# Moving the GELU of the picked experts' hidden values ahead of the DRAM round trip

A Trainium2 kernel in raw Bass, reviewed for correctness before it was run.

## The reference

~~~python
import jax, jax.numpy as jnp
from jax import lax
import numpy as np
D_MODEL = 1024
BATCH = 1
SEQ = 512
DEPTH = 2
DEC_BATCH = 8
DEC_SEQ = 1
PAST_LEN = 4096
PAGE_SIZE = 128
D_MIX = 2 * D_MODEL
CONV_WIDTH = 4
CHUNK = 64
NORM_EPS = 1e-6
SSD_WIDTH = D_MIX // 2
SSD_HEAD_DIM = 64
SSD_HEADS = SSD_WIDTH // SSD_HEAD_DIM
SSD_GROUPS = 2
SSD_HPG = SSD_HEADS // SSD_GROUPS
SSD_STATE = 128
SSD_CONV_DIM = SSD_WIDTH + 2 * SSD_GROUPS * SSD_STATE
RET_WIDTH = D_MIX // 4
RET_HEADS = 4
RET_HEAD_DIM = RET_WIDTH // RET_HEADS
ROPE_BASE = 10000.0
LRU_WIDTH = D_MIX // 4
LRU_BLOCKS = 8
LRU_BLOCK_DIM = LRU_WIDTH // LRU_BLOCKS
LRU_C = 8.0
IN_WIDTH = SSD_WIDTH + SSD_CONV_DIM + SSD_HEADS + 4 * RET_WIDTH + 2 * LRU_WIDTH
PEER_KEYS = 128
PEER_EXPERTS = PEER_KEYS * PEER_KEYS
PEER_HEADS = 8
PEER_TOPK = 16
PEER_QUERY_DIM = 256
PEER_HALF = PEER_QUERY_DIM // 2
PEER_TOKEN_BLOCK = 256
kernel_name = 'hymba_ssd_retnet_rglru_peer_step'
def rmsnorm(x, w=None):
    xf = x.astype(jnp.float32)
    xf = xf * lax.rsqrt(jnp.mean(xf * xf, axis=-1, keepdims=True) + NORM_EPS)
    if w is not None:
        xf = xf * w.astype(jnp.float32)
    return xf
def causal_conv(x, buf, w, b):
    l = x.shape[1]
    xp = jnp.concatenate([buf.astype(x.dtype), x], axis=1)
    y = b.astype(x.dtype)
    for tap in range(CONV_WIDTH):
        y = y + xp[:, tap:tap + l] * w[tap]
    return y, xp[:, l:]
def rotary(x, pos):
    half = x.shape[-1] // 2
    inv = ROPE_BASE ** (-jnp.arange(half, dtype=jnp.float32) / half)
    ang = pos.astype(jnp.float32)[:, None] * inv[None, :]
    cos = jnp.cos(ang)[None, :, None, :]
    sin = jnp.sin(ang)[None, :, None, :]
    x1 = x[..., :half].astype(jnp.float32)
    x2 = x[..., half:].astype(jnp.float32)
    return jnp.concatenate([x1 * cos - x2 * sin, x1 * sin + x2 * cos], axis=-1).astype(x.dtype)
def pad_seq(a, pad):
    return jnp.pad(a, [(0, 0), (0, pad)] + [(0, 0)] * (a.ndim - 2))
def chunked_scan(q, k, v, log_a, s0):
    b, l = q.shape[:2]
    c = min(CHUNK, l)
    nc = -(-l // c)
    pad = nc * c - l
    q, k, v, log_a = (pad_seq(a, pad) for a in (q, k, v, log_a))
    split = lambda a: a.reshape((b, nc, c) + a.shape[2:])
    q, k, v = split(q), split(k), split(v)
    cum = jnp.cumsum(split(log_a.astype(jnp.float32)), axis=2)
    causal = jnp.tril(jnp.ones((c, c), bool))[None, None, :, :, None, None]
    seg = cum[:, :, :, None] - cum[:, :, None, :]
    decay = jnp.exp(jnp.where(causal, seg, -jnp.inf))
    scores = jnp.einsum('bzign,bzjgn->bzijg', q, k)
    y_intra = jnp.einsum('bzijgr,bzjgrp->bzigrp', scores[..., None] * decay, v)
    to_end = jnp.exp(cum[:, :, -1:] - cum)
    chunk_states = jnp.einsum('bzjgn,bzjgrp->bzgrnp', k, v * to_end[..., None])
    chunk_decay = jnp.exp(cum[:, :, -1])
    def carry(s, inp):
        cs, cd = inp
        return s * cd[..., None, None] + cs, s
    s_final, s_in = lax.scan(carry, s0.astype(jnp.float32),
                             (jnp.moveaxis(chunk_states, 1, 0), jnp.moveaxis(chunk_decay, 1, 0)))
    s_in = jnp.moveaxis(s_in, 0, 1)
    y_inter = jnp.einsum('bzign,bzgrnp->bzigrp', q, s_in) * jnp.exp(cum)[..., None]
    y = (y_intra + y_inter).reshape((b, nc * c) + v.shape[3:])[:, :l]
    return y, s_final
def ssd_group(z, xbc, dt, s0, buf, conv_w, conv_b, dt_bias, a_log, d_skip, norm_w):
    b, l, _ = z.shape
    xbc, new_buf = causal_conv(xbc, buf, conv_w, conv_b)
    xbc = jax.nn.silu(xbc)
    xs = xbc[..., :SSD_WIDTH].reshape(b, l, SSD_GROUPS, SSD_HPG, SSD_HEAD_DIM)
    bm = xbc[..., SSD_WIDTH:SSD_WIDTH + SSD_GROUPS * SSD_STATE].reshape(b, l, SSD_GROUPS, SSD_STATE)
    cm = xbc[..., SSD_WIDTH + SSD_GROUPS * SSD_STATE:].reshape(b, l, SSD_GROUPS, SSD_STATE)
    dt = jax.nn.softplus(dt.astype(jnp.float32) + dt_bias.astype(jnp.float32)).reshape(b, l, SSD_GROUPS, SSD_HPG)
    log_a = -dt * jnp.exp(a_log.astype(jnp.float32)).reshape(SSD_GROUPS, SSD_HPG)
    y, s = chunked_scan(cm, bm, xs * dt[..., None], log_a,
                        s0.reshape(b, SSD_GROUPS, SSD_HPG, SSD_STATE, SSD_HEAD_DIM))
    y = y + d_skip.astype(jnp.float32).reshape(SSD_GROUPS, SSD_HPG, 1) * xs
    y = rmsnorm(y.reshape(b, l, SSD_WIDTH) * jax.nn.silu(z.astype(jnp.float32)), norm_w)
    return y, s.reshape(b, SSD_HEADS, SSD_STATE, SSD_HEAD_DIM), new_buf
def retention_group(q, k, v, g, s0, pos):
    b, l, _ = q.shape
    q = rotary(q.reshape(b, l, RET_HEADS, RET_HEAD_DIM), pos)
    k = rotary(k.reshape(b, l, RET_HEADS, RET_HEAD_DIM), pos) * (RET_HEAD_DIM ** -0.5)
    v = v.reshape(b, l, RET_HEADS, 1, RET_HEAD_DIM)
    log_gamma = jnp.log(1.0 - jnp.exp2(-5.0 - jnp.arange(RET_HEADS, dtype=jnp.float32)))
    log_a = jnp.broadcast_to(log_gamma[:, None], (b, l, RET_HEADS, 1))
    y, s = chunked_scan(q, k, v, log_a, s0.reshape(b, RET_HEADS, 1, RET_HEAD_DIM, RET_HEAD_DIM))
    y = rmsnorm(y[:, :, :, 0]).reshape(b, l, RET_WIDTH) * jax.nn.silu(g.astype(jnp.float32))
    return y, s.reshape(b, RET_HEADS, RET_HEAD_DIM, RET_HEAD_DIM)
def lru_combine(left, right):
    a_l, b_l = left
    a_r, b_r = right
    return a_l * a_r, a_r * b_l + b_r
def rglru_group(gate, xr, h0, buf, conv_w, conv_b, wa, ba, wi, bi, lam):
    b, l, _ = xr.shape
    xr, new_buf = causal_conv(xr, buf, conv_w, conv_b)
    xb = xr.reshape(b, l, LRU_BLOCKS, LRU_BLOCK_DIM)
    r = jax.nn.sigmoid(jnp.einsum('blhi,hij->blhj', xb, wa).reshape(b, l, LRU_WIDTH) + ba).astype(jnp.float32)
    i = jax.nn.sigmoid(jnp.einsum('blhi,hij->blhj', xb, wi).reshape(b, l, LRU_WIDTH) + bi).astype(jnp.float32)
    log_a = -LRU_C * r * jax.nn.softplus(-lam.astype(jnp.float32))
    u = jnp.sqrt(-jnp.expm1(2.0 * log_a)) * (i * xr.astype(jnp.float32))
    a_cum, h = lax.associative_scan(lru_combine, (jnp.exp(log_a), u), axis=1)
    h = h + a_cum * h0.astype(jnp.float32)[:, None]
    y = h * jax.nn.gelu(gate.astype(jnp.float32), approximate=False)
    return y, h[:, -1], new_buf
def peer_ffn(x, wq, keys, u_tab, v_tab):
    b, l, d = x.shape
    t = b * l
    tb = min(PEER_TOKEN_BLOCK, t)
    nb = -(-t // tb)
    xt = jnp.pad(x.reshape(t, d), ((0, nb * tb - t), (0, 0))).reshape(nb, tb, d)
    def block(xb):
        q = (xb @ wq).reshape(tb, PEER_HEADS, 2, PEER_HALF)
        s = jnp.einsum('thcn,hckn->thck', q, keys).astype(jnp.float32)
        s_top, i_top = lax.top_k(s, PEER_TOPK)
        cand = s_top[:, :, 0, :, None] + s_top[:, :, 1, None, :]
        cidx = i_top[:, :, 0, :, None] * PEER_KEYS + i_top[:, :, 1, None, :]
        sc, sel = lax.top_k(cand.reshape(tb, PEER_HEADS, PEER_TOPK * PEER_TOPK), PEER_TOPK)
        idx = jnp.take_along_axis(cidx.reshape(tb, PEER_HEADS, PEER_TOPK * PEER_TOPK), sel, axis=-1)
        gate = jax.nn.softmax(sc, axis=-1).reshape(tb, PEER_HEADS * PEER_TOPK)
        idx = idx.reshape(tb, PEER_HEADS * PEER_TOPK)
        act = jax.nn.gelu(jnp.einsum('td,ted->te', xb, u_tab[idx]).astype(jnp.float32), approximate=False)
        return jnp.einsum('te,ted->td', (gate * act).astype(xb.dtype), v_tab[idx])
    y = lax.map(block, xt).reshape(nb * tb, d)[:t]
    return y.reshape(b, l, d)
def layer(x, pos, state, w):
    (n1, w_in, scw, scb, dtb, alog, dsk, snw, lcw, lcb, wa, ba, wi, bi, lam,
     w_out, n2, wq, keys, u_tab, v_tab) = w
    ssd_s, ssd_buf, ret_s, lru_h, lru_buf = state
    h = rmsnorm(x, n1).astype(x.dtype)
    sizes = [SSD_WIDTH, SSD_CONV_DIM, SSD_HEADS, RET_WIDTH, RET_WIDTH, RET_WIDTH, RET_WIDTH, LRU_WIDTH]
    z, xbc, dt, q, k, vr, g, gate, xr = jnp.split(h @ w_in, np.cumsum(sizes).tolist(), axis=-1)
    y_ssd, ssd_s, ssd_buf = ssd_group(z, xbc, dt, ssd_s, ssd_buf, scw, scb, dtb, alog, dsk, snw)
    y_ret, ret_s = retention_group(q, k, vr, g, ret_s, pos)
    y_lru, lru_h, lru_buf = rglru_group(gate, xr, lru_h, lru_buf, lcw, lcb, wa, ba, wi, bi, lam)
    mix = jnp.concatenate([y_ssd, y_ret, y_lru], axis=-1).astype(x.dtype)
    x = x + mix @ w_out
    x = x + peer_ffn(rmsnorm(x, n2).astype(x.dtype), wq, keys, u_tab, v_tab)
    new_state = tuple(s.astype(x.dtype) for s in (ssd_s, ssd_buf, ret_s, lru_h, lru_buf))
    return x, new_state
def setup_inputs(seed: int = 0) -> dict:
    key = jax.random.key(seed)
    ks = iter(jax.random.split(key, 40))
    nrm = lambda shape, scale: jax.random.normal(next(ks), shape, jnp.float32) * scale
    gain = lambda shape: 1.0 + nrm(shape, 0.01)
    dt0 = jnp.exp(jax.random.uniform(next(ks), (DEPTH, SSD_HEADS), jnp.float32, np.log(1e-3), np.log(1e-1)))
    a0 = jax.random.uniform(next(ks), (DEPTH, LRU_WIDTH), jnp.float32, 0.9, 0.999) ** (1.0 / LRU_C)
    return {
        'x_prompt': nrm((BATCH, SEQ, D_MODEL), 1.0),
        'x_sample': nrm((DEC_BATCH, DEC_SEQ, D_MODEL), 1.0),
        'state_ssd': nrm((DEPTH, DEC_BATCH, SSD_HEADS, SSD_STATE, SSD_HEAD_DIM), 0.5),
        'state_ssd_conv': nrm((DEPTH, DEC_BATCH, CONV_WIDTH - 1, SSD_CONV_DIM), 1.0),
        'state_ret': nrm((DEPTH, DEC_BATCH, RET_HEADS, RET_HEAD_DIM, RET_HEAD_DIM), 1.0),
        'state_lru': nrm((DEPTH, DEC_BATCH, LRU_WIDTH), 1.0),
        'state_lru_conv': nrm((DEPTH, DEC_BATCH, CONV_WIDTH - 1, LRU_WIDTH), 1.0),
        'norm1_w': gain((DEPTH, D_MODEL)),
        'w_in': nrm((DEPTH, D_MODEL, IN_WIDTH), D_MODEL ** -0.5),
        'ssd_conv_w': nrm((DEPTH, CONV_WIDTH, SSD_CONV_DIM), CONV_WIDTH ** -0.5),
        'ssd_conv_b': nrm((DEPTH, SSD_CONV_DIM), 0.01),
        'ssd_dt_bias': dt0 + jnp.log(-jnp.expm1(-dt0)),
        'ssd_a_log': jnp.log(jax.random.uniform(next(ks), (DEPTH, SSD_HEADS), jnp.float32, 1.0, 16.0)),
        'ssd_d': gain((DEPTH, SSD_HEADS)),
        'ssd_norm_w': gain((DEPTH, SSD_WIDTH)),
        'lru_conv_w': nrm((DEPTH, CONV_WIDTH, LRU_WIDTH), CONV_WIDTH ** -0.5),
        'lru_conv_b': nrm((DEPTH, LRU_WIDTH), 0.01),
        'lru_wa': nrm((DEPTH, LRU_BLOCKS, LRU_BLOCK_DIM, LRU_BLOCK_DIM), LRU_BLOCK_DIM ** -0.5),
        'lru_ba': nrm((DEPTH, LRU_WIDTH), 0.01),
        'lru_wi': nrm((DEPTH, LRU_BLOCKS, LRU_BLOCK_DIM, LRU_BLOCK_DIM), LRU_BLOCK_DIM ** -0.5),
        'lru_bi': nrm((DEPTH, LRU_WIDTH), 0.01),
        'lru_lambda': jnp.log(a0) - jnp.log1p(-a0),
        'w_out': nrm((DEPTH, D_MIX, D_MODEL), D_MIX ** -0.5),
        'norm2_w': gain((DEPTH, D_MODEL)),
        'peer_wq': nrm((DEPTH, D_MODEL, PEER_HEADS * PEER_QUERY_DIM), D_MODEL ** -0.5),
        'peer_keys': nrm((DEPTH, PEER_HEADS, 2, PEER_KEYS, PEER_HALF), PEER_HALF ** -0.5),
        'peer_u': nrm((DEPTH, PEER_EXPERTS, D_MODEL), D_MODEL ** -0.5),
        'peer_v': nrm((DEPTH, PEER_EXPERTS, D_MODEL), PEER_HEADS ** -0.5),
        'final_norm_w': gain((D_MODEL,)),
    }
def reference(x_prompt, x_sample, state_ssd, state_ssd_conv, state_ret, state_lru, state_lru_conv,
              norm1_w, w_in, ssd_conv_w, ssd_conv_b, ssd_dt_bias, ssd_a_log, ssd_d, ssd_norm_w,
              lru_conv_w, lru_conv_b, lru_wa, lru_ba, lru_wi, lru_bi, lru_lambda, w_out,
              norm2_w, peer_wq, peer_keys, peer_u, peer_v, final_norm_w):
    bp, lp, _ = x_prompt.shape
    act_dtype = x_prompt.dtype
    pos_p = jnp.arange(lp)
    pos_s = PAST_LEN + jnp.arange(x_sample.shape[1])
    zero_state = (jnp.zeros((bp, SSD_HEADS, SSD_STATE, SSD_HEAD_DIM), act_dtype),
                  jnp.zeros((bp, CONV_WIDTH - 1, SSD_CONV_DIM), act_dtype),
                  jnp.zeros((bp, RET_HEADS, RET_HEAD_DIM, RET_HEAD_DIM), act_dtype),
                  jnp.zeros((bp, LRU_WIDTH), act_dtype),
                  jnp.zeros((bp, CONV_WIDTH - 1, LRU_WIDTH), act_dtype))
    hp, hs = x_prompt, x_sample
    new_p, new_s = [], []
    for i in range(DEPTH):
        w = (norm1_w[i], w_in[i], ssd_conv_w[i], ssd_conv_b[i], ssd_dt_bias[i], ssd_a_log[i], ssd_d[i],
             ssd_norm_w[i], lru_conv_w[i], lru_conv_b[i], lru_wa[i], lru_ba[i], lru_wi[i], lru_bi[i],
             lru_lambda[i], w_out[i], norm2_w[i], peer_wq[i], peer_keys[i], peer_u[i], peer_v[i])
        hp, st_p = layer(hp, pos_p, zero_state, w)
        hs, st_s = layer(hs, pos_s, (state_ssd[i], state_ssd_conv[i], state_ret[i], state_lru[i],
                                     state_lru_conv[i]), w)
        new_p.append(st_p)
        new_s.append(st_s)
    y_prompt = rmsnorm(hp, final_norm_w).astype(act_dtype)
    y_sample = rmsnorm(hs, final_norm_w).astype(x_sample.dtype)
    stk = lambda states, j: jnp.stack([s[j] for s in states])
    return (y_prompt, y_sample,
            stk(new_p, 0), stk(new_p, 1), stk(new_p, 2), stk(new_p, 3), stk(new_p, 4),
            stk(new_s, 0), stk(new_s, 1), stk(new_s, 2), stk(new_s, 3), stk(new_s, 4))
_drawn_inputs = setup_inputs
def setup_inputs(seed=0):
    import zlib
    import numpy as np
    out = dict(_drawn_inputs(seed))
    spreads = {}
    factors = {'ssd_d': 3.237, 'lru_ba': 8.0, 'lru_bi': 6.641, 'final_norm_w': 5.481}
    for name, (base, spread) in spreads.items():
        noise = np.random.default_rng([zlib.crc32(name.encode()), seed]).standard_normal(out[name].shape)
        drawn = base * np.exp(spread * noise) if base else spread * noise
        out[name] = __import__('jax').numpy.asarray(drawn.astype(out[name].dtype))
    for name, factor in factors.items():
        out[name] = (out[name] * factor).astype(out[name].dtype)
    return out
~~~

## The kernel before

This version passed the check below.

Parts that the change does not touch are left out, as marked.

~~~python
from contextlib import ExitStack
import numpy as np
import concourse.bass as bass
from concourse import mybir
F32 = mybir.dt.float32
U32 = mybir.dt.uint32
ACT = mybir.ActivationFunctionType
ALU = mybir.AluOpType
AX = mybir.AxisListType
DEPTH, D, SEQ, NS = 2, 1024, 512, 8
T = SEQ + NS
HALF = T // 2
PAST = 4096
EPS = 1e-6
KT = D // 128
H_SSD, P_SSD, N_SSD = 16, 64, 128
H_RET, D_RET = 4, 128
KEYS, H_PEER, TOPK = 128, 8, 16
HC = 2 * H_PEER
SLOTS = H_PEER * TOPK
CH = 128
NCH = SEQ // CH
XBC, XR, KV, Q, Z, G, GATE = 0, 12, 16, 24, 28, 36, 40
NT = 44
Y_SSD, Y_RET, MIX = 16, 24, 28
UNITS = NT + 16 + 16
RING = 4
TILES_L = 1 + NT + 8 + 16
GRP = 4
NG = KEYS // GRP
EARLY = 1
PICKED, DENSE = 256, T - 256
NB, BT = 6, DENSE // 6
QUADS = BT // 4
NQ = NB * QUADS
AB = 24
BLOCKS = [(PICKED + 88 * i, 88) for i in range(3)] + [(128 * i, 128) for i in range(2)]
NBLK, ND = len(BLOCKS), 3
TT = 128
SG = 8
NSG = 2 * SLOTS // SG
NROW = 8
EXPERTS = KEYS * KEYS
TILES_1 = NG * GRP
SCORES_AT = {2: 1, 19: 2, 35: 3, 50: 4}
TURN_AT = {18: 0, 34: 1, 49: 2}
TAKE_AT = {9: 1, 24: 2, 39: 3, 54: 4}
EXP_AT = {14: 0, 29: 1, 45: 2, 60: 3, 75: 4}
QUADS_FROM = 86
def quads_after(i):
    return range(max(i - QUADS_FROM, 0) * 2, min(max(i + 1 - QUADS_FROM, 0) * 2, NQ))
ROWS_AT = 18
def sums_due(n):
    return NSG if n == NG - 1 else max(0, min(NSG, int((28.7 * (n + 1) - 16.0) / 26.8)))
C_N1, C_N2, C_CW, C_CB, C_D, C_NW, C_BA, C_BI, C_LAM, NCOL = 0, 8, 16, 80, 96, 104, 112, 116, 120, 124
K_COS, K_SIN, K_PERM, K_ID, K_MASK, K_DM, K_GAM, K_TE, K_IOTA, K_ONE, K_FW, NCST = np.cumsum(
    [0, T, T, 128, 128, 128, 4 * CH, 4 * CH, 4, 128, 128, 8]).tolist()
CHEAD = 16
GAMMA_CH = [float((1.0 - 2.0 ** (-5 - h)) ** CH) for h in range(H_RET)]
GAMMA = [float(1.0 - 2.0 ** (-5 - h)) for h in range(H_RET)]
SCALE = D_RET ** -0.5
def decoder_step(nc, x, w, wdt, keys, u_tab, v_tab, cols, heads, cbuf, h0, wblk, s_ssd, s_ret, cst, gates, early,
                 y, o_ssd_p, o_ret_p, o_tail, o_cbuf, o_lru, o_ssd_s, o_ret_s):
    with ExitStack() as ctx:
        def sb(name, shape):
            return ctx.enter_context(nc.sbuf_tensor(name, shape, F32))
        def sem(name):
            return ctx.enter_context(nc.semaphore(name))
# ... lines 69 to 71 left out
        C = sb("C", [128, NCST])
        mask = ctx.enter_context(nc.sbuf_tensor("mask", [128, 2, 128], mybir.dt.bfloat16))
# ... lines 74 to 86 left out
        PN = NT * T
        AN = PN + 11360
        AR = sb("AR", [128, AN])
        P = AR[:, 0:PN].rearrange("p (i t) -> p i t", t=T)
# ... lines 91 to 104 left out
        btok = take((2, CH))
        vtok = take((H_RET, CH))
        kend = take((H_RET, CH))
        sc = take((2, CH))
        mr = take((H_RET, CH))
        dec = take((2, 4, CH))
        ec = take((2, 4, CH))
        cd = take((H_SSD,))
        tok = take((3, H_SSD))
        crow = take((4, CH))
        S = take((H_SSD, P_SSD))
        Sr = take((H_RET, D_RET))
        top[0] = PN
        rs = take((T,))
        cv = take((2, T))
        rt = take((2, T))
        dtr = take((T,))
        rows_tmp = take((4, T))
        top[0] = PN
        RW = H_SSD * P_SSD + H_SSD + H_RET * D_RET
        tk_s = take((RW,))
        rm_s = take((RW,))
        st_s_t = [take((H_SSD, P_SSD)) for _ in range(RING)]
        sr_s_t = [take((H_RET, D_RET)) for _ in range(RING)]
        ab_s = take((H_SSD,))
        sdt = take((H_SSD,))
        rows_kept = take((4, T))
        R_CUM, R_NCUM, R_DT, R_TE = range(4)
        def row(i):
            return (rows_kept[0:H_SSD, i, :] if i < 4 else rows_tmp[0:H_SSD, i - 4, :])
        top[0] = PN + T
        rr, la, lt = (take((4, T)) for _ in range(3))
        top[0] = 0
        U = [take((8, GRP * 128)) for _ in range(2)]
        gh = take((2, DENSE))
        row_at = take((2, SLOTS)).bitcast(U32)
        hid_at = take((2, SLOTS)).bitcast(U32)
        gate = take((2, SLOTS))
        hid = take((2, SLOTS))
        act_h = take((2, SLOTS))
        cf = take((2, SLOTS))
        spare = take((2048,))
        h_buf = [spare[:, i * GRP * PICKED:(i + 1) * GRP * PICKED].rearrange("p (e t) -> p e t", t=PICKED) for i in range(2)]
        y_tok = [spare[:, i * D:(i + 1) * D] for i in range(2)]
        PEER = top[0]
        gijT = take((3, DENSE))
        CHOICE = top[0]
        kT = take((HC, KEYS))
        qT = take((HC, T))
        s_sb = take((HC, KEYS))
        s_top = take((HC, TOPK))
        i_u = take((HC, TOPK)).bitcast(U32)
        i_f = take((HC, TOPK))
        c_top = take((H_PEER, TOPK))
        sel = take((H_PEER, TOPK)).bitcast(U32)
        j_u = take((2, SLOTS)).bitcast(U32)
        j_f = take((2, SLOTS))
        gsum = take((2, H_PEER))
        gij = take((3, SLOTS))
        oh = take((SLOTS, TOPK))
        cand = take((H_PEER, TOPK * TOPK))
        top[0] = CHOICE
        stage = [take((KEYS, BT)) for _ in range(2)]
        Ah = take((AB, 128))
        Bh = take((AB, 128))
        top[0] = PEER
        V = [take((GRP, D)) for _ in range(2)]
        gt = [take((NB * GRP * BT,)).rearrange("p (n c) -> p n c", n=NB) for _ in range(2)]
        gate_tiles = gates.rearrange("n p c -> (n p c)").rearrange("(g p n c) -> n p g c", g=NG, p=128, n=NB)
        gate_rows = gates.rearrange("n p c -> (n p c)").rearrange("(g p c) -> g p c", g=NG, p=128)
        W = [take((GRP, DENSE)) for _ in range(2)]
        v_buf = [take((D,)) for _ in range(NROW)]
        hidden = [nc.dram_tensor(f"hidden{l}", (NG, 128, GRP * PICKED), F32, kind="Internal").ap() for l in range(DEPTH)]
        hid_one = [h.rearrange("g p (c o) -> (g p c) o", o=1) for h in hidden]
        v_rows = v_tab.rearrange("l g p e d -> (l g p e) d")
        PS = ctx.enter_context(nc.psum_tensor("PS", [128, 8, 512], F32))
        ident, ones = C[:, K_ID:K_ID + 128], C[:, K_ONE:K_ONE + 128]
        iota = C[:, K_IOTA:K_IOTA + 128]
        def halves(bank):
# ... lines 184 to 187 left out
            return slice(i * HALF, (i + 1) * HALF)
        ld_x, ld_small, ld_keys = sem("ld_x"), sem("ld_small"), sem("ld_keys")
        ld_w = [sem(f"ld_w{i}") for i in range(RING)]
        w_free, pj, pj_free = sem("w_free"), sem("pj"), sem("pj_free")
        w_half = sem("w_half")
        n_sq, n_ss, n_rt, n_h = sem("n_sq"), sem("n_ss"), sem("n_rt"), sem("n_h")
        raw, dt_raw = sem("raw"), sem("dt_raw")
        conv, act_x, mixin = sem("conv"), sem("act_x"), sem("mixin")
        rot_p, rot_x = sem("rot_p"), sem("rot_x")
        dt_q, dt_e, dt_r = sem("dt_q"), sem("dt_e"), sem("dt_r")
        ck_0 = sem("ck_0")
        ck_x, ck_r = sem("ck_x"), sem("ck_r")
        ck_t, ck_tok, ck_atok = sem("ck_t"), sem("ck_tok"), sem("ck_atok")
        ck_s, ck_sc, ck_mr = sem("ck_s"), sem("ck_sc"), sem("ck_mr")
        ck_seg, ck_exp, ck_m = sem("ck_seg"), sem("ck_exp"), sem("ck_m")
        ck_y, ck_yr, ck_ye = sem("ck_y"), sem("ck_yr"), sem("ck_ye")
        ck_st, ck_S, st_p = sem("ck_st"), sem("ck_S"), sem("st_p")
        s_t, s_tk = sem("s_t"), sem("s_tk")
        s_rm, s_bc, s_new = sem("s_rm"), sem("s_bc"), sem("s_new")
        s_y, s_ye = sem("s_y"), sem("s_ye")
        ld_s, st_s = ([sem(f"{n}_s{i}") for i in range(RING)] for n in ("ld", "st"))
        yn_y, yn_sq, yn_ss, yn_rt, yn_m = (sem(f"yn_{n}") for n in ("y", "sq", "ss", "rt", "m"))
        yn_g = sem("yn_g")
        lr_p, lr_a, lr_t = sem("lr_p"), sem("lr_a"), sem("lr_t")
        lr_q, lr_r, lr_h = sem("lr_q"), sem("lr_r"), sem("lr_h")
        states_out, small_out = sem("states_out"), sem("small_out")
        x_mid, st_small = sem("x_mid"), sem("st_small")
        q_in, q_s, q_sc = sem("q_in"), sem("q_s"), sem("q_sc")
        q_sm, q_ex, q_g = sem("q_sm"), sem("q_ex"), sem("q_g")
        q_tp, q_tr, q_at = sem("q_tp"), sem("q_tr"), sem("q_at")
        q_free = sem("q_free")
        g_ab, g_mm, g_cp = sem("g_ab"), sem("g_mm"), sem("g_cp")
        g_out = [sem("g_out0"), sem("g_out1")]
        ld_u, ld_v, ld_g = ([sem(f"ld_{n}{i}") for i in range(2)] for n in "uvg")
        m_pick, m_cp = sem("m_pick"), sem("m_cp")
        m_h, m_gelu, m_w, m_y, m_acc = (sem(f"m_{n}") for n in ("h", "gelu", "w", "y", "acc"))
        h_out = [sem(f"h_out{i}") for i in range(2)]
        ld_h = [sem(f"ld_h{i}") for i in range(4)]
        ld_row = [sem(f"ld_row{i}") for i in range(NROW)]
        e_act, e_sum, y_tp, y_add = sem("e_act"), sem("e_sum"), sem("y_tp"), sem("y_add")
        st_y = sem("st_y")
        passed = sem("passed")
        v_seq, a_seq = sem("v_seq"), sem("a_seq")
        def apart(eng):
            eng.sem_inc(passed, 1)
        class Order:
            def __init__(self, eng, s):
                self.eng, self.s, self.n, self.settled = eng, s, 0, 0
            def restart(self):
                assert self.settled == self.n
                apart(self.eng)
                self.eng.sem_clear(self.s)
                self.n = self.settled = 0
            def mark(self, ins):
                ins.then_inc(self.s, 1)
                self.n += 1
            def settle(self):
                self.eng.wait_ge(self.s, self.n)
                self.settled = self.n
            def then(self, ins):
                self.mark(ins)
                self.settle()
        block = ctx.enter_context(nc.Block())
        @block.sync
        def _(sp):
            sp.dma_start(xT[:, :, :], x).then_inc(ld_x, 16)
            sp.dma_start(C[:, :], cst).then_inc(ld_x, 16)
            for s, n in ((w_free, RING), (pj_free, 2)):
                sp.sem_inc(s, n)
            for s in (small_out, states_out, ck_seg, ck_S, ck_ye, ck_st, ck_m, s_new, s_ye, s_bc, act_x, rot_x, *st_s):
                sp.sem_inc(s, 1)
            for l in range(DEPTH):
                def load_unit(g, s):
                    sp.dma_start(ring[:, s, :, :], w[l, g * RING + s]).then_inc(ld_w[s], 16)
                G_IN, G_OUT, freed, tiles = NT // RING, 4, (NT + 16) * l, l * TILES_L + NT + 1
                with sp.Fori(0, G_IN) as g:
                    for s in range(RING):
                        sp.wait_ge(w_free, freed + g * RING + s + 1)
                        load_unit(g, s)
# ... lines 267 to 291 left out
                for j in range(NG):
                    b = j % 2
                    sp.wait_ge(m_pick, (n0 + j + 1) * GRP)
                    load_u((j + 2) % NG, b)
                    sp.wait_ge(m_cp, (n0 + j + 1) * GRP)
                    sp.dma_start(hidden[l][j], h_buf[b].rearrange("p e t -> p (e t)")).then_inc(h_out[b], 16)
                for b in range(2):
                    sp.wait_ge(g_out[b], 16 * (NB // 2) * (l + 1))
# ... lines 300 to 310 left out
        def _(pool):
            for l in range(DEPTH):
                if l > 0:
                    pool.wait_ge(m_acc, l * NG * KT)
                    pool.wait_ge(y_add, 4 * l)
                    apart(pool)
                for dst, src in ((col[:, :], cols[l]), (head[:, :], heads[l]), (cb[:, :, :, :], cbuf[l]),
# ... lines 318 to 354 left out
                def pick_hidden(k):
                    a, o = k // (NSG // 2), k % (NSG // 2) * SG
                    for s in range(o, o + SG):
                        pool.indirect_dma_start(hid[:, a, s:s + 1], None, hid_one[l],
                                                bass.IndirectOffsetOnAxis(hid_at[0:TT, a, s:s + 1], 0)).then_inc(ld_h[k % 4], 16)
                def gather_v(k):
                    a, o = k // (NSG // 2), k % (NSG // 2) * SG
                    for s in range(o, o + SG):
                        g = (l * 2 + a) * SLOTS + s
                        if g >= NROW:
                            pool.wait_ge(e_sum, g - NROW + 1)
                        pool.indirect_dma_start(v_buf[s % NROW][0:TT], None, v_rows,
                                                bass.IndirectOffsetOnAxis(row_at[0:TT, a, s:s + 1], 0),
                                                l * EXPERTS * D).then_inc(ld_row[s % NROW], 16)
                pool.wait_ge(q_at, 2 * (l + 1))
# ... lines 370 to 376 left out
                pick_hidden(1)
                for k in range(NSG):
                    gather_v(k)
                    if k + 2 < NSG:
                        pick_hidden(k + 2)
            pool.wait_ge(st_p, 32 * DEPTH)
            pool.wait_ge(st_small, 48 * DEPTH)
        @block.tensor
        def _(pe):
# ... lines 386 to 402 left out
            for l in range(DEPTH):
# ... lines 404 to 592 left out
                def picked_product(j, e):
                    i = (l * NG + j) * GRP + e
                    if i > 1:
                        pe.wait_ge(m_cp, i - 1)
                    product(j % 2, e, 2 * (e % 2), slice(0, PICKED)).then_inc(m_pick, 1)
                def dense_product(j, b, e):
                    i = (l * NG + j) * GRP + e
                    if i > 1:
                        pe.wait_ge(m_gelu, i - 1)
                    product(b, e, 2 * (e % 2) + 1, slice(PICKED, T)).then_inc(m_h, 1)
                def dense_products(j):
                    pe.wait_ge(ld_u[j % 2], 16 * (l * NG + (NG + j) // 2 + 1))
# ... lines 605 to 644 left out
                def feature_rows(a):
                    n = l * 2 + a
                    pe.wait_ge(e_sum, (n + 1) * SLOTS)
                    if n > 0:
                        pe.wait_ge(y_add, 2 * n)
                    for k in range(KT):
                        last = pe.transpose(PS[:, 5 + 2 * (k // 4), (k % 4) * TT:(k % 4 + 1) * TT], y_tok[a][0:TT, k * 128:(k + 1) * 128],
                                            C[0:TT, K_ID:K_ID + TT])
                    last.then_inc(y_tp, 1)
                dense_products(0)
                for i in range(NG):
# ... lines 656 to 663 left out
        def _(act):
            A = act.activation
# ... lines 666 to 675 left out
            for l in range(DEPTH):
                own.restart()
                tile0 = l * TILES_L
                if l > 0:
                    act.wait_ge(y_add, 4 * l)
                norm(2 * l, m_acc, (l * NG - 1) * KT)
                act.wait_ge(pj, tile0 + 1)
                A(two(dtr[0:H_SSD, :]), PS[0:H_SSD, 6:8, 0:HALF], ACT.Copy).then_inc(dt_raw, 1)
                def take_tile(g, s, func, done):
                    act.wait_ge(pj, tile0 + g * RING + s + 2)
# ... lines 686 to 699 left out
                act.sem_inc(pj_free, 1)
                group_loop(0, 1, ACT.Copy, raw)
                act.wait_ge(dt_q, 2 * l + 2)
                A(row(5), row(5), ACT.Exp, scale=-1.0).then_inc(dt_e, 1)
                A(c8[:, 1, :], c8[:, 1, :], ACT.Exp, scale=-1.0).then_inc(dt_e, 1)
                A(nA[:, :], head[:, 1:2], ACT.Exp).then_inc(dt_e, 1)
                group_loop(1, 2, ACT.Copy, raw)
                act.wait_ge(dt_q, 2 * l + 3)
                A(row(R_TE)[:, 0:SEQ], row(R_TE)[:, 0:SEQ], ACT.Exp).then_inc(dt_e, 1)
                A(row(R_CUM)[:, SEQ:T], row(4)[:, SEQ:T], ACT.Exp).then_inc(dt_e, 1)
                group_loop(2, 5, ACT.Copy, raw, 2, ACT.Silu)
                group_loop(5, 6, ACT.Copy, raw, 2, ACT.Copy)
                group_loop(6, 7, ACT.Copy, raw)
                group_loop(7, 8, ACT.Silu, mixin)
                with act.Fori(0, NS // RING) as i:
                    own.restart()
                    for s in range(RING):
                        n = l * NS + i * RING + s
                        take_tile(i + 8, s, ACT.Silu, mixin)
                        act.wait_ge(s_y, n + 1)
                        A(P[:, Y_SSD:Y_SSD + 12, bass.ds(i * RING + s + SEQ, 1)], PS[:, 7, H_SSD:H_SSD + 12].unsqueeze(2), ACT.Copy).then_inc(s_ye, 1)
                        act.dma_start(o_ssd_s[l, i * RING + s], st_s_t[s].rearrange("p a b -> p (a b)")).then_inc(st_s[s], 16)
                        act.dma_start(o_ret_s[l, i * RING + s], sr_s_t[s].rearrange("p a b -> p (a b)")).then_inc(st_s[s], 16)
                group_loop(10, 11, ACT.Gelu, mixin)
                act.wait_ge(act_x, 16 * l + 16 + 1)
                apart(act)
                act.wait_ge(rot_x, 8 * l + 8 + 1)
                apart(act)
                with act.Fori(0, NCH) as c:
# ... lines 729 to 731 left out
                    apart(act)
                    A(xc[:, 0:12, :], Pc[:, XBC:XBC + 12, c, :], ACT.Copy).then_inc(ck_x, 1)
                    A(xc[:, 12:24, :], Pc[:, KV:KV + 12, c, :], ACT.Copy).then_inc(ck_x, 1)
                    act.wait_ge(ck_t, it + 1)
                    act.wait_ge(ck_st, it + 1)
                    A(btok.rearrange("p a b -> p (a b)"), PS[:, 2, 0:2 * CH], ACT.Copy).then_inc(ck_atok, 1)
                    A(vtok.rearrange("p a b -> p (a b)"), PS[:, 4, :], ACT.Copy).then_inc(ck_atok, 1)
                    act.wait_ge(ck_s, it + 1)
                    act.wait_ge(ck_m, 12 * it + 1)
                    A(sc.rearrange("p a b -> p (a b)"), PS[:, 5, 0:2 * CH], ACT.Copy).then_inc(ck_sc, 1)
                    act.wait_ge(ck_tok, 4 * it + 1)
                    for q in range(4):
# ... lines 744 to 752 left out
                    apart(act)
                    A(Pc[:, Y_SSD:Y_SSD + 8, c, :], PS[:, 0:2, :].rearrange("p b (i j) -> p (b i) j", j=CH), ACT.Copy).then_inc(ck_ye, 1)
                    act.wait_ge(ck_yr, it + 1)
                    apart(act)
                    A(Pc[:, Y_RET:Y_RET + 4, c, :], PS[:, 4, :].rearrange("p (i j) -> p i j", j=CH), ACT.Copy).then_inc(ck_ye, 1)
                for n in range(8):
                    i, j = n // 2, n % 2
                    act.wait_ge(lr_p, 8 * l + n + 1)
                    A(two(hT[:, 4 * j + i, :]), halves(6 * j), ACT.Sigmoid,
                      bias=col[:, (C_BA, C_BI)[j] + i:(C_BA, C_BI)[j] + i + 1]).then_inc(lr_a, 1)
                act.wait_ge(ck_ye, 2 * NCH * (l + 1) + 1)
                act.wait_ge(s_ye, NS * (l + 1) + 1)
                A(P[:, 8:12, :], P[:, Y_RET:Y_RET + 4, :], ACT.Square).then_inc(yn_sq, 1)
                for k in range(8):
                    act.wait_ge(yn_y, 8 * l + k + 1)
                    A(P[:, k, :], P[:, Y_SSD + k, :], ACT.Square).then_inc(yn_sq, 1)
                act.wait_ge(yn_ss, 2 * l + 1)
                A(rr[:, :, 0:SEQ], PS[:, 0:4, :], ACT.Sqrt, bias=eps[:, 0:1], scale=1.0 / D_RET).then_inc(yn_rt, 1)
                A(rr[:, :, SEQ:T], PS[:, 6, 0:4 * NS].rearrange("p (h s) -> p h s", s=NS), ACT.Sqrt,
                  bias=eps[:, 0:1], scale=1.0 / D_RET).then_inc(yn_rt, 1)
                act.wait_ge(yn_ss, 2 * l + 2)
                A(two(rs), halves(4), ACT.Sqrt, bias=eps[:, 0:1], scale=1.0 / D).then_inc(yn_rt, 1)
                act.wait_ge(lr_a, 8 * l + 8)
                for i in range(4):
                    A(la[:, i, :], hT[:, i, :], ACT.Exp, scale=c8[:, 4, i:i + 1]).then_inc(lr_t, 1)
                    A(lt[:, i, :], hT[:, i, :], ACT.Tanh, scale=c8[:, 5, i:i + 1]).then_inc(lr_t, 1)
                act.wait_ge(lr_t, 9 * l + 8)
                A(hT[:, 0:4, :], lt, ACT.Identity, bias=C[:, K_ONE:K_ONE + 1]).then_inc(lr_t, 1)
                act.wait_ge(lr_q, l + 1)
                A(lt, lt, ACT.Sqrt).then_inc(lr_r, 1)
                norm(2 * l + 1, x_mid, KT * l)
                for b in range(RING):
                    act.wait_ge(st_s[b], 32 * (NS // RING) * (l + 1) + 1)
                apart(act)
                with act.Fori(0, 4) as g:
                    own.restart()
                    for s in range(RING):
                        act.wait_ge(pj, tile0 + NT + 9 + g * RING + s + 1)
                        own.then(A(two(qT[:, g * RING + s, :]), halves(2 * (s % 2)), ACT.Copy))
                        act.sem_inc(pj_free, 1)
                        act.sem_inc(w_free, 1)
                        act.sem_inc(q_in, 1)
                def take_hidden(j, e):
                    i = (l * NG + j) * GRP + e
                    act.wait_ge(m_pick, i + 1)
                    if l * NG + j > 1:
                        act.wait_ge(h_out[j % 2], 16 * (l * (NG // 2) + j // 2))
                    A(h_buf[j % 2][:, e, :], PS[:, 2 * (e % 2), 0:PICKED], ACT.Copy).then_inc(m_cp, 1)
                def dense_gelu(i, e):
                    act.wait_ge(m_h, (l * NG + i) * GRP + e + 1)
                    if (l * NG + i) * GRP + e > 1:
                        act.wait_ge(m_w, (l * NG + i) * GRP + e - 1)
                    A(gh[:, e % 2, :], PS[:, 2 * (e % 2) + 1, 0:DENSE], ACT.Gelu).then_inc(m_gelu, 1)
                def take_scores(m):
                    n, c = l * NBLK + m, BLOCKS[m][1]
                    act.wait_ge(q_s, n + 1)
                    if n > 0:
                        act.wait_ge(q_free, n)
                    A(s_sb[0:c, :, :].rearrange("p a b -> p (a b)"), PS[0:c, 4:8, :].rearrange("p a b -> p (a b)"), ACT.Copy).then_inc(q_sc, 1)
                def gate_exps(m):
                    n, c = l * NBLK + m, BLOCKS[m][1]
                    act.wait_ge(q_sm, n + 1)
                    g = gij[0:c, 0, :] if m < ND else gate[0:c, m - ND, :]
                    A(g, g, ACT.Exp).then_inc(q_ex, 1)
                def take_turned(m):
                    c = BLOCKS[m][1]
                    act.wait_ge(q_tp, l * ND + m + 1)
                    A(gijT[:, :, m * c:(m + 1) * c], PS[:, 4, 0:3 * c].rearrange("p (a c) -> p a c", a=3), ACT.Copy).then_inc(q_tr, 1)
                def gate_quad(q):
                    n, b = l * NQ + q, q // QUADS % 2
                    act.wait_ge(g_mm, n + 1)
                    stores = l * (NB // 2) + q // QUADS // 2
                    if q % QUADS == 0 and stores > 0:
                        act.wait_ge(g_out[b], 16 * stores)
                    o = 4 * (q % QUADS)
                    A(stage[b][:, :, o:o + 4].rearrange("p k t -> p t k"),
                      PS[:, 5 + q % 2, :].rearrange("p (t k) -> p t k", k=KEYS), ACT.Copy).then_inc(g_cp, 1)
                    if q % QUADS == QUADS - 1:
                        act.wait_ge(g_cp, n + 1)
                        act.dma_start(gate_tiles[q // QUADS], stage[b].rearrange("p (g r) t -> p g (r t)", r=GRP)).then_inc(g_out[b], 16)
                act.wait_ge(q_in, HC * (l + 1))
                take_scores(0)
                for j in range(NG):
                    for e in range(GRP):
                        i = j * GRP + e
                        take_hidden(j, e)
                        if i in TAKE_AT:
                            take_scores(TAKE_AT[i])
                        if i in EXP_AT:
                            gate_exps(EXP_AT[i])
                        if i in TURN_AT:
                            take_turned(TURN_AT[i])
                        for q in quads_after(i):
                            gate_quad(q)
                for q in range(quads_after(TILES_1 - 1).stop, NQ):
                    gate_quad(q)
                for b in range(2):
                    act.wait_ge(g_out[b], 16 * (NB // 2) * (l + 1))
                    apart(act)
                def picked_gelu(k):
                    a, o = k // (NSG // 2), k % (NSG // 2) * SG
                    act.wait_ge(ld_h[k % 4], 16 * SG * (l * (NSG // 4) + k // 4 + 1))
                    A(act_h[0:TT, a, o:o + SG], hid[0:TT, a, o:o + SG], ACT.Gelu).then_inc(e_act, 1)
                taken = 0
                for i in range(NG):
                    for e in range(GRP):
                        dense_gelu(i, e)
                    while taken < sums_due(i):
                        picked_gelu(taken)
                        taken += 1
            act.wait_ge(y_add, 4 * DEPTH)
            norm(2 * DEPTH, m_acc, (DEPTH * NG - 1) * KT)
            for b in range(RING):
                act.wait_ge(st_s[b], 32 * DEPTH * (NS // RING) + 1)
        @block.vector
        def _(dve):
            own = Order(dve, v_seq)
            ts, tt, stt = dve.tensor_scalar, dve.tensor_tensor, dve.scalar_tensor_tensor
            def norm(m, w_col):
                dve.wait_ge(n_rt, m + 1)
                own.then(dve.reciprocal(rs, rs))
                for k in range(KT):
                    stt(hT[:, k, :], xT[:, k, :], w_col[:, k:k + 1], rs, ALU.mult, ALU.mult).then_inc(n_h, 1)
            def log1p_of(e, s, w, acc):
                own.then(ts(s, e, 2.0, None, ALU.add))
                own.then(dve.reciprocal(s, s))
                own.then(tt(s, e, s, ALU.mult))
                own.then(tt(w, s, s, ALU.mult))
                own.then(ts(acc, w, 1.0 / 17, None, ALU.mult))
                for k in (15, 13, 11, 9, 7, 5, 3):
                    own.then(stt(acc, acc, 1.0 / k, w, ALU.add, ALU.mult))
                own.then(stt(acc, acc, 1.0, s, ALU.add, ALU.mult))
            dve.memset(eps[:, :], EPS).then_inc(dt_q, 1)
            dve.wait_ge(ld_x, 32)
            own.then(tt(AR[:, 0:128], ident, iota, ALU.mult))
            own.then(dve.tensor_reduce(ramp[:, 0:1], AR[:, 0:128], AX.X, ALU.add))
            own.then(ts(ramp[:, 1:2], ramp[:, 0:1], float(TT), None, ALU.add))
            dve.tensor_copy(mask[:, 0, :], ident)
            dve.tensor_copy(mask[:, 1, :], C[:, K_MASK:K_MASK + CH])
            for l in range(DEPTH):
                own.restart()
                tile0 = l * TILES_L
                dve.wait_ge(ld_small, 96 * l + 96)
                norm(2 * l, col[:, C_N1:C_N1 + 8])
                dve.wait_ge(small_out, l + 1)
                for tap in range(2):
                    own.mark(dve.tensor_copy(cbn[:, :, tap, :], cb[:, :, tap + 1, :]))
                own.settle()
                dve.wait_ge(dt_raw, l + 1)
# ... lines 902 to 950 left out
                with dve.Fori(0, 4) as i:
                    own.restart()
                    for j, t0 in enumerate((KV, Q)):
                        X = P[:, t0 + i, :]
# ... lines 955 to 996 left out
                with dve.Fori(0, NCH) as c:
# ... lines 998 to 1000 left out
                    X = PS[:, 0:2, :].rearrange("p b (h q) -> p (b h) q", q=P_SSD)
# ... lines 1002 to 1065 left out
                with dve.Fori(0, 2) as g:
                    own.restart()
                    for m in range(RING):
                        dve.wait_ge(pj, tile0 + NT + 1 + g * RING + m + 1)
                        X = two(xT[:, g * RING + m, :])
# ... lines 1071 to 1075 left out
                for m in range(NBLK):
                    own.restart()
                    n = l * NBLK + m
                    R, c = slice(0, BLOCKS[m][1]), BLOCKS[m][1]
                    g_tok = gij[R, 0, :] if m < ND else gate[R, m - ND, :]
                    def top16(vals, rows, out, idx):
                        for half in range(2):
# ... lines 1083 to 1112 left out
                    for side in range(2):
                        own.then(tt(oh[R], C[R, K_IOTA:K_IOTA + TOPK].unsqueeze(1).to_broadcast([c, SLOTS, TOPK]),
                                    j_f[R, side, :].unsqueeze(2).to_broadcast([c, SLOTS, TOPK]), ALU.is_equal))
                        oh4 = oh[R].rearrange("p (h k) j -> p h k j", k=TOPK)
                        own.then(tt(oh4, oh4, i_f[R].rearrange("p (h c) j -> p h c j", c=2)[:, :, side, :].unsqueeze(2).to_broadcast(shape), ALU.mult))
                        own.then(dve.tensor_reduce(gij[R, 1 + side, :].unsqueeze(2), oh[R], AX.X, ALU.add))
                    if m >= ND:
# ... lines 1120 to 1125 left out
                        own.then(stt(gij[R, 2, :], j_f[R, 0, :], -127.0, gij[R, 2, :], ALU.mult, ALU.add))
                        own.mark(dve.tensor_copy(row_at[R, a, :], gij[R, 2, :]))
                        own.then(ts(hid_at[R, a, :], gij[R, 2, :], float(PICKED), ramp[R, a:a + 1], ALU.mult, ALU.add))
                        dve.sem_inc(q_at, 1)
                    dve.wait_ge(q_ex, n + 1)
                    g3 = g_tok.rearrange("p (h k) -> p h k", k=TOPK)
                    own.then(dve.tensor_reduce(gsum[R, 0, :].unsqueeze(2), g3, AX.X, ALU.add))
                    own.then(dve.reciprocal(gsum[R, 1, :], gsum[R, 0, :]))
                    own.then(tt(g3, g3, gsum[R, 1, :].unsqueeze(2).to_broadcast([c, H_PEER, TOPK]), ALU.mult))
                    if m < ND:
                        dve.sem_inc(q_g, 1)
                dve.wait_ge(q_tr, ND * (l + 1))
                own.restart()
                for q in range(NQ):
                    n, s = l * NQ + q, 4 * q % AB
                    if n >= AB // 4:
                        dve.wait_ge(g_mm, n - AB // 4 + 1)
                    for r in range(4):
                        t = slice(4 * q + r, 4 * q + r + 1)
                        ts(Ah[:, s + r, :], iota, gijT[:, 1, t], gijT[:, 0, t], ALU.is_equal, ALU.mult).then_inc(g_ab, 1)
                    tt(Bh[:, s:s + 4, :], iota.unsqueeze(1).to_broadcast([128, 4, KEYS]),
                       gijT[:, 2, 4 * q:4 * q + 4].unsqueeze(2).to_broadcast([128, 4, KEYS]), ALU.is_equal).then_inc(g_ab, 1)
                def gating(i):
                    n, b = l * NG + i, i % 2
                    dve.wait_ge(ld_g[b], 16 * (n // 2 + 1))
                    if n > 1:
                        dve.wait_ge(m_y, (n - 1) * KT)
                    for e in range(GRP):
                        dve.wait_ge(m_gelu, n * GRP + e + 1)
                        tt(W[b][:, e, :].rearrange("p (n c) -> p n c", c=BT), gh[:, e % 2, :].rearrange("p (n c) -> p n c", c=BT),
                           gt[b][:, :, e * BT:(e + 1) * BT], ALU.mult).then_inc(m_w, 1)
                def adding(i):
                    for d in range(KT):
                        dve.wait_ge(m_y, (l * NG + i) * KT + d + 1)
                        X = xT[:, d, PICKED:T]
                        tt(X, X, PS[:, 4 + 2 * (d % 2), 0:DENSE], ALU.add).then_inc(m_acc, 1)
                def weighted_sum(k):
                    a, o = k // (NSG // 2), k % (NSG // 2) * SG
                    y_a = y_tok[a][0:TT]
                    dve.wait_ge(e_act, l * NSG + k + 1)
                    own.then(tt(cf[0:TT, a, o:o + SG], act_h[0:TT, a, o:o + SG], gate[0:TT, a, o:o + SG], ALU.mult))
                    for s in range(o, o + SG):
                        g = (l * 2 + a) * SLOTS + s
                        v, c = v_buf[s % NROW][0:TT], cf[0:TT, a, s:s + 1]
                        dve.wait_ge(ld_row[s % NROW], 16 * (g // NROW + 1))
                        if s == 0:
                            ts(y_a, v, c, None, ALU.mult).then_inc(e_sum, 1)
                        else:
                            dve.wait_ge(e_sum, g)
                            stt(y_a, v, c, y_a, ALU.mult, ALU.add).then_inc(e_sum, 1)
                def add_rows(a):
                    dve.wait_ge(y_tp, l * 2 + a + 1)
                    for i in range(2):
                        X = xT[:, 4 * i:4 * i + 4, a * TT:(a + 1) * TT]
                        tt(X, X, PS[:, 5 + 2 * i, 0:4 * TT].rearrange("p (k c) -> p k c", c=TT), ALU.add).then_inc(y_add, 1)
                own.restart()
                gating(0)
                summed = 0
                for i in range(NG):
                    if i + 1 < NG:
                        gating(i + 1)
                    adding(i)
                    if i == ROWS_AT:
                        add_rows(0)
                    while summed < sums_due(i):
                        weighted_sum(summed)
                        summed += 1
                add_rows(1)
                dve.wait_ge(m_acc, KT * NG * (l + 1))
                dve.wait_ge(y_add, 4 * (l + 1))
            own.restart()
            norm(2 * DEPTH, C[:, K_FW:K_FW + 8])
def kernel(**inputs):
    import concourse.bacc as _bacc
    from concourse.bass_utils import run_bass_kernel_spmd as _run
    i = {k: np.ascontiguousarray(v) for k, v in inputs.items()}
    def feat(a):
        return a.reshape(DEPTH, -1, 128).transpose(0, 2, 1)
    stream = np.concatenate([i["x_prompt"][0], i["x_sample"][:, 0]])
    ins = {"x": stream.reshape(T, KT, 128).transpose(2, 1, 0)}
# ... lines 1206 to 1238 left out
    ang = np.tile((inv[:, None] * pos[None, :]).astype(np.float32), (2, 1)).astype(np.float64)
# ... lines 1240 to 1246 left out
    gam = np.tile(np.concatenate([np.exp((np.arange(CH) + 1) * g) for g in lg])[None], (128, 1))
    te = np.stack([np.exp((CH - 1 - np.arange(CH)) * g) * SCALE for g in lg], axis=1)
    cst = np.concatenate([np.cos(ang), np.sin(ang), perm, np.eye(128), mask, dm, gam, te,
                          np.tile(np.arange(128.0)[None], (128, 1)), np.ones((128, 128))], axis=1).astype(np.float32)
# ... lines 1251 to 1256 left out
    args = {n: nc.dram_tensor(n, a.shape, F32, kind="ExternalInput").ap() for n, a in ins.items()}
    args["gates"] = nc.dram_tensor("gates", (NB, 128, KEYS * BT), F32, kind="Internal").ap()
    args["early"] = nc.dram_tensor("early", (EARLY, 128, GRP * T), F32, kind="Internal").ap()
    args |= {n: nc.dram_tensor(n, s, F32, kind="ExternalOutput").ap() for n, s in outs.items()}
# ... lines 1261 to 1274 left out
~~~

## The change

GELU is elementwise, so it can be applied while the hidden values of the first 256 tokens are evacuated from PSUM, instead of after the chosen ones have been gathered back. `take_hidden` therefore uses `ACT.Gelu` where it used `ACT.Copy`, at the same cost per element. The `picked_gelu` pass, its buffer `act_h` and its semaphore `e_act` go away. The vector engine now waits on the gather semaphores itself and multiplies `hid` by the gate directly.

~~~diff
--- before.py
+++ after.py
@@ -140,9 +140,8 @@
         row_at = take((2, SLOTS)).bitcast(U32)
         hid_at = take((2, SLOTS)).bitcast(U32)
         gate = take((2, SLOTS))
         hid = take((2, SLOTS))
-        act_h = take((2, SLOTS))
         cf = take((2, SLOTS))
         spare = take((2048,))
         h_buf = [spare[:, i * GRP * PICKED:(i + 1) * GRP * PICKED].rearrange("p (e t) -> p e t", t=PICKED) for i in range(2)]
         y_tok = [spare[:, i * D:(i + 1) * D] for i in range(2)]
@@ -223,9 +222,9 @@
         m_h, m_gelu, m_w, m_y, m_acc = (sem(f"m_{n}") for n in ("h", "gelu", "w", "y", "acc"))
         h_out = [sem(f"h_out{i}") for i in range(2)]
         ld_h = [sem(f"ld_h{i}") for i in range(4)]
         ld_row = [sem(f"ld_row{i}") for i in range(NROW)]
-        e_act, e_sum, y_tp, y_add = sem("e_act"), sem("e_sum"), sem("y_tp"), sem("y_add")
+        e_sum, y_tp, y_add = sem("e_sum"), sem("y_tp"), sem("y_add")
         st_y = sem("st_y")
         passed = sem("passed")
         v_seq, a_seq = sem("v_seq"), sem("a_seq")
         def apart(eng):
@@ -796,9 +795,9 @@
                     i = (l * NG + j) * GRP + e
                     act.wait_ge(m_pick, i + 1)
                     if l * NG + j > 1:
                         act.wait_ge(h_out[j % 2], 16 * (l * (NG // 2) + j // 2))
-                    A(h_buf[j % 2][:, e, :], PS[:, 2 * (e % 2), 0:PICKED], ACT.Copy).then_inc(m_cp, 1)
+                    A(h_buf[j % 2][:, e, :], PS[:, 2 * (e % 2), 0:PICKED], ACT.Gelu).then_inc(m_cp, 1)
                 def dense_gelu(i, e):
                     act.wait_ge(m_h, (l * NG + i) * GRP + e + 1)
                     if (l * NG + i) * GRP + e > 1:
                         act.wait_ge(m_w, (l * NG + i) * GRP + e - 1)
@@ -848,19 +847,11 @@
                     gate_quad(q)
                 for b in range(2):
                     act.wait_ge(g_out[b], 16 * (NB // 2) * (l + 1))
                     apart(act)
-                def picked_gelu(k):
-                    a, o = k // (NSG // 2), k % (NSG // 2) * SG
-                    act.wait_ge(ld_h[k % 4], 16 * SG * (l * (NSG // 4) + k // 4 + 1))
-                    A(act_h[0:TT, a, o:o + SG], hid[0:TT, a, o:o + SG], ACT.Gelu).then_inc(e_act, 1)
-                taken = 0
                 for i in range(NG):
                     for e in range(GRP):
                         dense_gelu(i, e)
-                    while taken < sums_due(i):
-                        picked_gelu(taken)
-                        taken += 1
             act.wait_ge(y_add, 4 * DEPTH)
             norm(2 * DEPTH, m_acc, (DEPTH * NG - 1) * KT)
             for b in range(RING):
                 act.wait_ge(st_s[b], 32 * DEPTH * (NS // RING) + 1)
@@ -1161,10 +1152,10 @@
                         tt(X, X, PS[:, 4 + 2 * (d % 2), 0:DENSE], ALU.add).then_inc(m_acc, 1)
                 def weighted_sum(k):
                     a, o = k // (NSG // 2), k % (NSG // 2) * SG
                     y_a = y_tok[a][0:TT]
-                    dve.wait_ge(e_act, l * NSG + k + 1)
-                    own.then(tt(cf[0:TT, a, o:o + SG], act_h[0:TT, a, o:o + SG], gate[0:TT, a, o:o + SG], ALU.mult))
+                    dve.wait_ge(ld_h[k % 4], 16 * SG * (l * (NSG // 4) + k // 4 + 1))
+                    own.then(tt(cf[0:TT, a, o:o + SG], hid[0:TT, a, o:o + SG], gate[0:TT, a, o:o + SG], ALU.mult))
                     for s in range(o, o + SG):
                         g = (l * 2 + a) * SLOTS + s
                         v, c = v_buf[s % NROW][0:TT], cf[0:TT, a, s:s + 1]
                         dve.wait_ge(ld_row[s % NROW], 16 * (g // NROW + 1))
~~~

## The check

The check is the build for the chip, then a run in the instruction-level simulator with its race detector on. The run must end, and the outputs must be finite and agree with the reference within bounds. The ways it can end:

A. it passes
B. a data race: two accesses to the same memory (SBUF, PSUM or DRAM) that nothing orders, a PSUM bank conflict among them
C. a semaphore race: a wait that different increments can meet, or an increment or clear that is not ordered with a wait and can change what the wait sees
D. deadlock or hang: instructions wait on each other for ever, whether the build finds the cycle, the simulator stops, or the run times out
E. NaN or inf turns up in an output or on the way
F. wrong values: finite, but they differ from the reference by more than the check allows
G. a read of memory that was never written or still holds another tile's data, or an access out of bounds
H. the build refuses the kernel: no space, an operand or instruction that the hardware rules do not allow, or a check of the builder such as low-precision accumulation
I. the chip stops the program with an error

## The review, before the run

**`ld_h` counts (most at risk).** `pick_hidden(k)` issues SG = 8 gathers of +16, which is 128 on `ld_h[k % 4]`. NSG = 32, so each of the four semaphores gets 8 rounds per layer. The new wait, `16 * SG * (l * (NSG // 4) + k // 4 + 1)`, is 128 for k = 0, 256 for k = 4, and 1152 for k = 0 in layer 1. All three are exact.

Increments of a later round must not meet the wait for chunk k. `pick_hidden(k + 4)` follows `gather_v(k + 2)`, whose last gather waits for `e_sum >= g - NROW + 1`. Within layer 0 that is 8k + 16, the end of `weighted_sum(k + 1)`. The vector engine passed its `ld_h` wait for k before that. Across layers the pool waits for `q_at`, which the vector engine raises after all of layer 0. The chain used to go through ACT and is now shorter.

**`hid`.** The gathers write it and the vector engine reads it after the full count. Nothing is written in place. The read is settled by `own.then`. In layer 1 ACT overwrites this region with P tiles only after `act.wait_ge(y_add, 4 * l)`. `y_add` follows every weighted sum, so it also covers the gathers' reads of `hid_at` and `row_at`. The layer 1 gathers come after `q_at`.

**`y_tok` over `h_buf`.** Both are views of `spare`. The vector engine's first write of `y_tok` needs the hidden stores to have finished. Those stores must complete before the gathers read `hidden`, so the `ld_h` wait carries that order. The removed `e_act` carried nothing more. The pool's waits before its first gather are among the omitted lines and did not change.

**Other order that `e_act` gave.** The vector engine's writes of `W` wait for `m_gelu`, and ACT issues its dense GELUs after its `g_out` waits. In layer 0 the first eight row gathers fill every `v_buf` without any `e_sum` wait. The pool's own waits therefore already had to protect that region.

**Arena shift.** Removing `act_h` lowers everything after `hid` by 256 words.
- `cf` is at 9744 to 10000 and `spare` at 10000 to 12048.
- PEER is 12048 and CHOICE is 12840.
- `kT` is at 12840 to 14888, `qT` ends at 23208, and `s_sb` is at 23208 to 25256.
- `v_buf` ends at 32656, below AN = 34240.

From `cf` on, the relative offsets are unchanged. U, `gh`, `row_at`, `hid_at`, `gate` and `hid` do not move. Only overlaps with the earlier phase change, among them:
- `s_sb` now touches `rs` (22880 to 23400). The second norm's reads of `rs` precede the query projection, which precedes the scores.
- `kT` reaches into tile 24, but it overlapped the MIX tiles both before and after, so its load already had to follow the output projection.

The shift is 1024 bytes, so alignment holds.

**PSUM.** `take_hidden` reads the same banks 0 and 2 under the same `m_pick` and `m_cp` waits. Only the function differs.

**Deadlock.** ACT loses a wait. `pick_hidden(k)` needs at most the sums of chunk k - 3, so no cycle forms.

**Numerics.** GELU commutes with a gather, and DRAM holds fp32. The visible code reads `hidden` only through `hid_one`, so GELU is applied once. The dense tokens keep `dense_gelu`. Exp is now mixed with Gelu at five points per layer, which costs table loads but changes no values. The Trainium skill (ScalarE: Activation LUTs) says a load is normally placed before every activation that needs one.

**Least trust.** The omitted lines, where a leftover use of `e_act` or `act_h` would stop the build, or a `kT` load could be ordered more loosely than the MIX overlap requires. The visible code has no remaining use of either name.

Chances: A 0.90, B 0.04, C 0.015, D 0.01, E 0.005, F 0.015, G 0.005, H 0.01, I 0.00.

Forecast: A.

## The result

The version passed the check. It also gave the right result on a Trainium2 chip.

## Which parts matter

Each of these was run through the same check:

- the change without its part at lines 227 to 227 (from `e_act, e_sum, y_tp, y_add = sem("e_act"), sem("e_sum"), sem("y_tp"), s`) of the kernel before: passed the check
- the change without its part at lines 800 to 800 (from `A(h_buf[j % 2][:, e, :], PS[:, 2 * (e % 2), 0:PICKED], ACT.Copy).then_`) of the kernel before: gave wrong values ("output 0 (1, 512, 1024): relative error 1.420e-01 (under 2e-2 is asked for); farthest at (0, 64, 325): 4.43135929107666 for 10.085918426513672 / output 1 (8, 1, 1024): relative error 2.351e-06 (under 2e-2 is asked for); farthest at (2, 0, 392): -3.714315414428711 for -3.7143871784210205 / output 2 (2, 1, 16, 128, 64): relative error 7.206e-03 (under 2e-2 is asked for); farthest at (1, 0, 12, 65, 24): 0.1499488204717636 for 0.16632600128650665")

## Why

**Where GELU is applied.** GELU acts on each value alone, so applying it before the DRAM round trip and the gather gives the same numbers as applying it after. In the new version the only GELU on the expert hidden values of tokens 0 to 255 is `A(h_buf[j % 2][:, e, :], PS[:, 2 * (e % 2), 0:PICKED], ACT.Gelu).then_inc(m_cp, 1)`.

The run that put `ACT.Copy` back on that line settles this. Output 0 was off by 1.420e-01, farthest at token 64, a picked token. Output 1, the sample tokens, stayed at 2.351e-06, because columns 512 to 519 are in the dense part and go through `dense_gelu`. Output 2 was off by 7.206e-03, farthest in layer 1. An error that layer 0 adds to the residual stream would do that. Keeping `picked_gelu` as well would have applied GELU twice (not run).

**`hid` and `ld_h`.** The gathers write `hid` and the vector engine now reads it. The order is `dve.wait_ge(ld_h[k % 4], 16 * SG * (l * (NSG // 4) + k // 4 + 1))`. Each chunk adds 8 × 16 = 128, and each semaphore gets 8 rounds per layer. The wait values are therefore 128 for k = 0, 256 for k = 4, and 1152 for k = 0 in layer 1, each the full count.

The full count is sound here because the next round has not yet added to it. `pick_hidden(k + 4)` comes after `gather_v(k + 2)`, whose last row has g = 8k + 23 in layer 0 and waits for `e_sum` at 8k + 16. That is the end of `weighted_sum(k + 1)`, so the wait for chunk k has already been passed.

With two semaphores this fails. `pick_hidden(k + 2)` follows `gather_v(k)`, which asks only for 8k, the end of `weighted_sum(k - 1)`. For k = 0 its increments could then help meet the wait for chunk k (not run).

**`y_tok` on top of `h_buf`.** Both are views of `spare`, and `GRP * PICKED` equals `D`, so `y_tok[i]` is exactly `h_buf[i]`. The first write of `y_tok[0]` comes after the `ld_h` wait. The gathers read `hidden`, so they must follow its stores, and those stores are what reads `h_buf`. The direct wait carries this order as the route through `e_act` did. The pool's own wait for the stores must be in lines left out. The race detector accepted the whole.

**Arena shift.** Dropping `act_h` moves `cf` and everything taken after it in that layout down by 256 words.
- `s_sb` now starts at 23208 and meets `rs` (22880 to 23400). `qT` covered all of `rs` before the change (15144 to 23464), and `s_sb` is written after `qT`, so the new overlap is ordered at least as late.
- `kT` now starts at 12840 and reaches tile 24. It overlapped MIX tiles before (to 15144) and still does (to 14888), so its load had to follow the output projection in both versions.

**End of a layer.** In layer 1 the P tiles overwrite `hid` and `cf` only after `act.wait_ge(y_add, 4 * l)`. `y_add` reaches 4 after `add_rows(1)`, hence after all 256 sums.

**The semaphore declaration.** The run that kept `e_act` declared also passed. The unused semaphore is harmless here, and its removal is only tidying.

**Not settled.** The orders inside lines left out (the pool's waits before its first gather, the `kT` load) are inferred from the pass, not read. No run tried another number of `ld_h` semaphores. No time is given, so any gain is not shown.

## On a chip

This version also gave the right result on a Trainium2 chip. A simulator pass alone may leave open whether the right activation table is active as Exp and Gelu alternate: the Trainium skill (ScalarE: Activation LUTs) says a function missing from the active set raises no fault and writes wrong values, and that the compiler back end normally places the loads that prevent it.

## The review in hindsight

The forecast was right. The deciding step was the `ld_h` one: it worked out that `pick_hidden(k + 4)` sits behind `e_sum` at "8k + 16, the end of `weighted_sum(k + 1)`", which closes the semaphore race once ACT is out of the chain. "GELU is applied once" was the other, and the run with `ACT.Copy` put back bears it out.

One small gap is in the arena part. It lists `s_sb` on `rs` and `kT` on tile 24, but does not say that `qT` had covered all of `rs` before the change, which is the shorter proof. It gives the new place of `spare` but does not name `spare` or `gijT` among the changed overlaps, though both also move by 256 words over the P tiles. Neither changes the result.

## What to carry to other kernels

When a pass between a DMA and its consumer is removed, the consumer takes over the DMA's semaphore. Check that the wait asks for the full count, and that increments of a later round cannot help meet it; here the next round on that semaphore is issued only after the consumer has passed the wait. When an elementwise function is moved across a gather, confirm that every path applies it exactly once; here the run with the function missing went wrong, farthest at a picked token, and left the sample tokens right. When a buffer is taken out of a bump-allocated arena, list the new overlaps of everything that moved and find what orders each.
